# A change to a kernel

A Trainium2 kernel in raw Bass. Each change is traced through the code before it is run; then its result is given, and at the end why.

## The inputs

From the reference program:

~~~python
D_MODEL = 2048
BATCH = 1
SEQ = 256
DEPTH = 1
N_MIXERS = 2
HEAD_DIM = 128
GDN_QK_HEADS = D_MODEL // HEAD_DIM
GDN_V_HEADS = 2 * GDN_QK_HEADS
GDN_CONV = 4
GDN_CHUNK = 64
GDN_DQK = GDN_QK_HEADS * HEAD_DIM
GDN_DV = GDN_V_HEADS * HEAD_DIM
GDN_CONV_CH = 2 * GDN_DQK + GDN_DV
GDN_IN = GDN_CONV_CH + GDN_DV + 2 * GDN_V_HEADS
NSA_Q_HEADS = D_MODEL // HEAD_DIM
NSA_KV_HEADS = NSA_Q_HEADS // 4
NSA_GROUP = NSA_Q_HEADS // NSA_KV_HEADS
N_BRANCH = 3
CMP_LEN = 32
CMP_STRIDE = 16
SLC_LEN = 64
SLC_TOP = 16
WINDOW = 512
NSA_QBLOCK = 64
NSA_DQ = NSA_Q_HEADS * HEAD_DIM
NSA_DKV = NSA_KV_HEADS * HEAD_DIM
NSA_IN = NSA_DQ + 6 * NSA_DKV + NSA_Q_HEADS * N_BRANCH
_FF_RAW = -(-8 * D_MODEL // 3)
D_FF = -(-_FF_RAW // 256) * 256
ROPE_THETA = 10000.0
POS_OFFSET_MAX = 32768
LN_EPS = 1e-5
NORM_EPS = 1e-6
ALPHA_DN = (2 * DEPTH) ** 0.25
BETA_DN = (8 * DEPTH) ** -0.25
CHUNK = 64
CONV_WIDTH = D_MODEL
CONV_K = 3
SSM_WIDTH = D_MODEL // 2
SSM_GROUP = 16
SSM_STATE = 64
def setup_inputs(seed=0):
    out = dict(first_inputs(seed))
    for name, value in second_inputs(seed + 1).items():
        if name != "x":
            out[name + "_2"] = value
    return out
def setup_inputs(seed=0):
    import zlib
    import numpy as np
    out = dict(_drawn_inputs(seed))
    spreads = {}
    factors = {'mod_b': 4.884,
     'ln_b': 3.617,
     'gdn_norm_w': 3.353,
     'norm_g_2': 5.887,
     'a_re_2': 64.0,
     'a_im_2': 64.0,
     'log_dt_2': 64.0,
     'b_re_2': 64.0,
     'b_im_2': 64.0,
     'c_re_2': 64.0,
     'c_im_2': 64.0,
     'b_glu_2': 200.0,
     'final_g_2': 22.039,
     'd_skip_2': 4.817,
     'w_glu_2': 7.005,
     'w_out_b_2': 4.262}
    for name, (base, spread) in spreads.items():
        noise = np.random.default_rng([zlib.crc32(name.encode()), seed]).standard_normal(out[name].shape)
        drawn = base * np.exp(spread * noise) if base else spread * noise
        out[name] = __import__('jax').numpy.asarray(drawn.astype(out[name].dtype))
    for name, factor in factors.items():
        out[name] = (out[name] * factor).astype(out[name].dtype)
    return out
~~~

## The kernel

This version passes the check below. Parts that the changes do not touch are left out, as marked.

~~~python
import math
from contextlib import ExitStack
import concourse.bass as bass
import concourse.mybir as mybir
F32 = mybir.dt.float32
F32R = mybir.dt.float32r
ALU = mybir.AluOpType
ACT = mybir.ActivationFunctionType
P = 128
T = 256
TT = T // P
D = 2048
KD = D // P
NH = 32
NQK = 16
NIT = NQK // 2
VH = 4
# ... lines 18 to 26 left out
V_MODB, V_C, V_FG = 0, 96, 112
# ... lines 28 to 33 left out
PEO = order("ssq", "rows", "gram", "ktok", "t2", "x2", "tx2", "u2", "x4", "tx4", "u4", "x8",
            "tx8", "u8", "x16", "tx16", "u16", "x32", "tx32", "u32", "x64", "ux64", "v0", "md0", "s", "o0", "r",
            "qs", "v1", "o1", "md1")
VO = order("qn", "qkn", "dt", "lt", "lm", "at", "tc", "uc", *[f"{a}{s}" for s in LEVELS for a in ("x", "t")],
           "x64", "u64", "md0", "o0", "rhs1", "o1", "oz", "md1", "on", "og")
AO = order("rnq", "rn", "exp", "kg", "vtok", "z", *[f"u{s}" for s in LEVELS], "v0", "s", "qs", "v1", "qkv", "rstd")
# ... lines 40 to 42 left out
NCH = 24
N_GDN = NCH * (NIT + 1)
RING = 3
# ... lines 46 to 55 left out
CK_O = CK_LAST + 20
CK_END = CK_O + 32
AHEAD = 3
W_GDN = 128 * (NIT + 1)
def out_chunk(t):
# ... lines 61 to 67 stand in the diff
    return sum(32 if chunk_of(g, m)[0] == 0 else 16 for m in range(n % 4, n + 1, 4))
C_V, C_BG, C_CG, C_ZA, C_U, C_ZB, C_GA, C_GB = 0, 2048, 4096, 6144, 8192, 9216, 10240, 12288
MAGIC = 12582912.0
LN2_HI = 0.693359375
LN2_LO = math.log(2.0) - LN2_HI
# ... lines 73 to 95 stand in the diff
        def sb(name, shape, dt=F32):
            return ctx.enter_context(nc.sbuf_tensor(name, shape, dt))
        def sem(name):
            return ctx.enter_context(nc.semaphore(name))
        ident = sb("ident", [P, P])
# ... lines 101 to 105 left out
        vc = sb("vc", [P, 640])
        cwv = vc[:, V_CW:V_CW + 256].rearrange("p (a t) -> p a t", a=4)
        identc = masks[:, 5, 0:64]
        pick2 = masks[0:2 * NH, 5, 64:64 + NH]
        modt = sb("modt", [P, 96])
        cst = sb("cst", [P, 4])
        sc1p = sb("sc1p", [P, KD])
        condt = sb("condt", [P, KD])
        x_at = nc.sbuf_base
        xT = sb("xT", [P, KD, T])
        h_at = nc.sbuf_base
        sb("hT", [P, KD, T])
# ... lines 118 to 133 left out
        oT = take(NH, T)
        xtok = oT[:, 0:16, :].rearrange("p a b -> p (a b)").rearrange("p (t n) -> p t n", t=TT)
        vstage = oT[:, 16:19, :].rearrange("p a b -> p (a b)")[:, 0:640].rearrange("p (t n) -> p t n", t=5)
        mw = [take(4, 512) for _ in range(2)]
# ... lines 138 to 155 left out
        mod_at.append(at[0])
# ... lines 157 to 166 left out
        tk = take(7, NH)
# ... lines 168 to 175 left out
        wm = [arena[:, o:o + 2048].rearrange("p (k n) -> p k n", n=512) for o in mod_at] + mw
        gx = take(4, T)
        cstage = gx[0:KD, 0, 0:P]
# ... lines 179 to 181 left out
        NWB = KD * 64
        wb = [nc.alloc_sbuf_tensor_at(f"wb{p}", [P, NWB], F32R, offset=arena_at + 4 * n)
              for p, n in (("h", tb_at), ("l", db_at))]
        def split(name, off, n):
            return [over(f"{name}{p}", arena_at + 4 * (off + i * n * T), n, T) for i, p in enumerate("hl")]
        ring = lambda i: wr[:, i, :].rearrange("p (k n) -> p k n", n=512)
        wraw = [ring(i) for i in range(4)]
        A1 = NH * T
        B1 = A1 + TT * D
        B2 = B1 + 8192
        o_s = [over("oh", x_at, NH, T), over("ol", arena_at, NH, T)]
        h_s = [over("hh", h_at, KD, T), over("hl", x_at, KD, T)]
        res = arena[:, A1:B1].rearrange("p (t n) -> p t n", t=TT)
        at[0] = 0
        hg_s = split("hg", 0, 4)
# ... lines 197 to 216 left out
        cols = take(3, KD)
# ... lines 218 to 292 left out
        pg = [ctx.enter_context(nc.psum_tensor(f"pg{i}", [P, 1024], F32)) for i in range(2)]
        pd = [ctx.enter_context(nc.psum_tensor(f"pd{i}", [P, 1024], F32)) for i in range(2)]
# ... lines 295 to 300 left out
        s_mod = [sem(f"s_mod{i}") for i in range(6)]
# ... lines 302 to 304 left out
        s_mc = sem("s_mc")
# ... lines 306 to 309 left out
        s_pk = sem("s_pk")
        s_mt = sem("s_mt")
        s_h1, s_h2, s_h3 = sem("s_h1"), sem("s_h2"), sem("s_h3")
# ... lines 313 to 327 left out
        s_a0 = sem("s_a0")
# ... lines 329 to 407 left out
        mod_w = A["mod_w"][0].rearrange("(k p) n -> p k n", p=P)
# ... lines 409 to 414 left out
        w_gu = A["ffn_w_gu"][0].rearrange("(k p) n -> p k n", p=P)
        w_down = A["ffn_w_down"][0].rearrange("(k p) n -> p k n", p=P)
        block = ctx.enter_context(nc.Block())
        @block.sync
        def _(sp):
# ... lines 420 to 429 stand in the diff
                dst, k = wraw[c % 4], slice(2 * kp, 2 * kp + 2)
                if grp == 0:
                    sp.dma_start(dst[:, :, 0:256], w_in[:, k, bass.ds(g * 256 + GQ, 256)]).then_inc(s_w[c % 4], 16)
                    sp.dma_start(dst[:, :, 256:512], w_in[:, k, bass.ds(g * 256 + GK, 256)]).then_inc(s_w[c % 4], 16)
                else:
                    sp.dma_start(dst, w_in[:, k, bass.ds(g * 512 + (GV if grp == 1 else GZ), 512)]).then_inc(s_w[c % 4], 16)
            for kind, n in LOADS:
                if kind == "chunk":
                    gdn_load(0, n)
                elif kind == "mod":
                    mod_load(n)
                else:
                    sp.dma_start(xtok, A["x"][0].rearrange("(t p) n -> p t n", p=P)).then_inc(s_x, 16)
            with sp.Fori(0, NIT - 1) as j:
                for c in range(NCH):
                    gdn_load(j + 1, c)
            for c in range(NCH):
                sp.wait_ge(s_low, NIT * NCH + (c + 1))
                g, k = c // 12, slice(2 * (c % 12), 2 * (c % 12) + 2)
                for i in range(2 if c < 8 else 1):
                    n = 256 if c < 8 else 512
                    col = 512 * g + 256 * i
                    sp.dma_start(wraw[c % 4][:, :, 256 * i:256 * i + n], w_out[:, k, col:col + n])\
                        .then_inc(s_w[c % 4], 16)
            def load(j, per, c, src):
                if isinstance(j, int) and c < 4:
                    sp.wait_ge(s_low, N_GDN + c + 1)
                sp.wait_ge(s_lc, j * per + (c + 1))
                sp.dma_start(wraw[c % 4], src).then_inc(s_w[c % 4], 16)
            def loads(j, per, c, w, first, n, cols=0):
                for t in range(n):
                    src = w[:, 2 * t:2 * t + 2, first:]
                    load(j, per, c + t, src[:, :, bass.ds(cols, 512)])
# ... lines 463 to 466 left out
            for half in range(2):
                for g in range(2):
                    loads(0, 0, 4 * half + 2 * g, w_out[:, 24 + 4 * half:28 + 4 * half, :], 512 * g, 2)
            for g in range(2):
                loads(0, 0, 8 + 16 * g, w_out, 512 * (g + 2), 16)
            loads(0, 0, CK_FF, w_gu, 0, 8)
            loads(0, 0, CK_FF + 8, w_gu, FF, 8)
            with sp.Fori(0, KF // 4 - 1) as j:
                loads(j, 24, CK_FB, w_gu, 512, 8, j * 512)
                down_loads(j, 24, CK_FB + 8, j)
                loads(j, 24, CK_FB + 16, w_gu, FF + 512, 8, j * 512)
            down_loads(0, 0, CK_FD, KF // 4 - 1)
            with sp.Fori(0, 2) as j:
                loads(j, 16, CK_HYB, w_in2, C_U, 8, j * 512)
                loads(j, 16, CK_HYB + 8, w_in2, C_ZB, 8, j * 512)
            with sp.Fori(0, 4) as j:
                for g, col in enumerate((C_V, C_CG, C_ZA, C_BG)):
                    loads(j, 32, CK_MIX + 8 * g, w_in2, col, 8, j * 512)
            loads(0, 0, CK_GA, w_in2, C_GA, 8)
            for i in range(2):
                loads(0, 0, CK_GLU + 4 * i, w_glu, 512 * i, 4)
            for n in range(4):
                c = CK_TAIL + 28 * n
                loads(0, 0, c, w_in2, C_GB + 512 * n, 8)
                loads(0, 0, c + 8, w_oa, 512 * n, 8)
                loads(0, 0, c + 16, w_ob, 512 * n, 4)
                if n < 3:
                    loads(0, 0, c + 20, w_in2, C_GA + 512 * (n + 1), 8)
            for g in range(4):
                loads(0, 0, CK_O + 8 * g, w_o, 512 * g, 8)
            for i in range(2 * TT):
                sp.wait_ge(s_fin, i + 1)
                t, half = i // 2, slice((i % 2) * 1024, (i % 2 + 1) * 1024)
                sp.dma_start(out[0, t * P:(t + 1) * P, half], res[:, t, half]).then_inc(s_out, 16)
            sp.wait_ge(s_out, 32 * TT)
        @block.gpsimd
        def _(pool):
            link, restart = chain(pool, s_gg)
            def mod_load(base, t):
                pool.wait_ge(s_acc, base + (t - 1))
                k = t % 4
                pool.dma_start(mw[t % 2], mod_w[:, 4 * k:4 * k + 4, bass.ds(base * 128 + (t // 4) * 512, 512)])\
                    .then_inc(s_mw[t % 2], 16)
            def low(g, c):
                pool.wait_ge(s_hi, g * NCH + (c + 1))
                nc.gpsimd.tensor_tensor(wl[c % RING][:], wraw[c % 4], wh[c % RING][:].bitcast(F32), ALU.subtract)\
# ... lines 513 to 516 left out
            with nc.allow_non_contiguous_dma("gate weights"):
                pool.dma_start(wba.rearrange("p (k n) -> p k n", k=KD), w_in[:, :, GB:GB + 64]).then_inc(s_wba, 16)
                pool.dma_start(alog[0:NH, 0:1], A["gdn_a_log"].rearrange("a h -> h a")).then_inc(s_wba, 16)
                pool.dma_start(alog[0:NH, 1:2], A["gdn_dt_bias"].rearrange("a h -> h a")).then_inc(s_wba, 16)
# ... lines 521 to 537 left out
            def batch(it, last=False):
                restart()
                rows = gcT[0:2 * NH, 0:P].unsqueeze(1).broadcast_to([2 * NH, VH, P])
                pick = pick2[:, bass.ds(it * VH, VH)].unsqueeze(2).broadcast_to([2 * NH, VH, P])
                nc.gpsimd.tensor_tensor(rowm[0:2 * NH], rows, pick, ALU.mult).then_inc(s_g, 1)
# ... lines 543 to 548 left out
                if not last:
                    for t in range(RING):
# ... lines 551 to 555 left out
            for t in range(21, NCH):
                low(0, t)
            for t in range(RING):
# ... lines 559 to 604 left out
            def row_load(dst, src, sem):
                pool.dma_start(dst, src.unsqueeze(0).broadcast_to([P, D])).then_inc(sem, 16)
# ... lines 607 to 628 left out
        @block.tensor
        def _(pe):
            def tr(dst, src):
                n = src.shape[0]
                return nc.tensor.transpose(dst, src, ident[0:n, 0:n])
            pe.wait_ge(s_cst, 1)
            pe.wait_ge(s_c, 16)
            tr(pd[1][:, 0:KD], cstage).then_inc(s_p0, 1)
            def mod_part(t):
# ... lines 638 to 644 stand in the diff
                m.then_inc(s_md, 1)
            def mod_cols(s):
                pe.wait_ge(s_mr, s + 1)
                for q in range(4):
                    m = nc.tensor.matmul(pd[0][:, q:q + 1], acc[:, s % 2, q * P:(q + 1) * P], sel, start=True, stop=True)
                m.then_inc(s_cs, 1)
            pe.wait_ge(s_a0, A0["cond"])
            mod_part(0)
            mod_part(1)
            pe.wait_ge(s_vec, 16 * N_VEC)
            for t, n in enumerate(V_ROWS):
                dst = pd[0][:, 512 + t * P:512 + t * P + n] if t < 4 else pd[1][:, 512:512 + n]
                m = tr(dst, vstage[0:n, t, :])
            m.then_inc(s_p0, 1)
            pe.wait_ge(s_x, 16)
            for kt in range(KD):
                b = kt // 4
                if kt == 8:
                    pe.wait_ge(s_a0, A0["vec"])
                if kt == 12:
                    pe.wait_ge(s_a0, A0["x0"])
                for t in range(TT):
                    m = tr((pg[0], pg[1], pd[1], pg[0])[b][:, (kt % 4) * T + t * P:(kt % 4) * T + (t + 1) * P],
                           xtok[:, t, kt * P:(kt + 1) * P])
                if kt % 4 == 3:
                    m.then_inc(s_p0, 1)
            mod_part(2)
            mod_part(3)
# ... lines 673 to 679 stand in the diff
                first_g = isinstance(g, int) and g == 0
                grp, kp = chunk_of(g, c)
                if c == 0 and not first_g:
                    pe.wait_ge(s_cd, g * 2 - 1)
                if c == 8 and not first_g:
# ... lines 685 to 687 left out
                pe.wait_ge(s_low, g * NCH + (c + 5))
                bank, first, last = pg[grp % 2], kp == 0, kp == 7
                if first_g and grp == 2:
                    bank = pd[1]
                if grp == 2:
                    for t in range(TT):
                        for k in range(2):
                            for i, (x, w) in enumerate(((0, wh), (0, wl), (1, wh))):
                                m = nc.tensor.matmul(halves(bank)[:, t, :], h_s[x][:, 2 * kp + k, t * P:(t + 1) * P],
                                                     w[c % RING][:, k, :], skip_group_check=True,
                                                     start=(first and k == 0 and i == 0),
# ... lines 699 to 701 left out
                    m.then_inc(s_pk, 1)
                    return
                for n in range(4):
                    if c == 0 and not first_g and n % 2 == 0:
                        pe.wait_ge(s_zo, 2 * g - 1 + n // 2)
                    for k in range(2):
                        for i, (w, x) in enumerate(((wh, 0), (wh, 1), (wl, 0))):
                            m = nc.tensor.matmul(bank[:, n * T:(n + 1) * T], w[c % RING][:, k, n * P:(n + 1) * P],
                                                 h_s[x][:, 2 * kp + k, :], skip_group_check=True,
                                                 start=(first and k == 0 and i == 0 and n % 2 == 0),
                                                 stop=(last and k == 1 and i == 2))
                m.then_inc(s_pk, 1)
            def ochunk(c):
                if c == 12:
                    pe.wait_ge(s_cd, NIT * 2)
                pe.wait_ge(s_low, NIT * NCH + (c + 5))
# ... lines 718 to 720 left out
                for h in range(TT):
                    if c == 0:
                        pe.wait_ge(s_zo, 2 * NIT - 1 + h)
                    for k in range(2):
                        for i, (x, w) in enumerate(((0, wh), (0, wl), (1, wh))):
                            m = nc.tensor.matmul(halves(pg[g])[:, h, :], o_s[x][:, 2 * kp + k, h * P:(h + 1) * P],
                                                 w[c % RING][:, k, :], skip_group_check=True,
# ... lines 728 to 734 stand in the diff
                                             skip_group_check=True)
# ... lines 736 to 745 stand in the diff
                        gchunk(0, n)
                    elif kind == "mod":
                        mod_part(n)
                    else:
                        mod_cols(n)
            def gate_flip_rows():
                pe.wait_ge(s_v0, V0["gc"])
                for t, (row, w) in enumerate(((3, 0), (3, 1), (2, 0), (2, 1), (0, 0))):
                    m = tr(pd[0][:, 512 + t * NH:512 + (t + 1) * NH], gx[0:NH, row, w * P:(w + 1) * P])
# ... lines 755 to 757 left out
            def delta(it):
                bp, bv, ba, bg = it * len(PEO), it * len(VO), it * len(AO), it * len(GO)
                def V(name): pe.wait_ge(s_v, bv + VO[name])
                def Ac(name): pe.wait_ge(s_a, ba + AO0 + AO[name])
                pe.wait_ge(s_sq1, it + 1)
# ... lines 763 to 769 stand in the diff
                m.then_inc(s_pe, 1)
                yield
                pe.wait_ge(s_g, bg + GO["rowm"])
                for n in range(2):
                    V(("qn", "qkn")[n])
                    r = slice(NH * n, NH * (n + 1))
# ... lines 776 to 798 left out
                def block(bank, half, i):
                    col = 512 * (i // 4) + 64 * (i % 4)
                    return bank[64 * half:64 * half + 64, col:col + 64]
# ... lines 802 to 806 left out
                def flip_blocks(bank, src, at):
                    for n in range(8):
                        for b in range(2):
                            r = slice(64 * b, 64 * b + 64)
                            m = nc.tensor.matmul(block(bank, b, slot(n)), src[r, at(n), :], ident[r, r],
# ... lines 812 to 814 left out
                for h in range(VH):
                    col = 512 * (h // 2) + 256 + P * (h % 2)
                    m = tr(pd[0][:, col:col + P], vT[:, h, P:T])
# ... lines 818 to 820 left out
                def x_step(s):
                    if s == 64:
                        for n in range(8):
                            m = nc.tensor.matmul(block(pd[par], n % 2, n // 2), lTb[0:64, n, 64:P], Tc[0:64, n, :],
                                                 start=True, stop=True)
                    else:
                        for b, n in each_block():
                            r = slice(64 * b, 64 * b + 64)
                            m = nc.tensor.matmul(block(pd[par], *crossed(s, b, n)), lTb[r, n, r], Tc[r, n, :],
# ... lines 830 to 835 left out
                for s in LEVELS:
# ... lines 837 to 843 left out
                    for b, n in each_block():
                        half, i = crossed(s, b, n)
                        r = slice(64 * half, 64 * half + 64)
                        m = nc.tensor.matmul(block(pd[par], b, slot(n)), Uc[r, i, :], Xc[r, i, :], start=True, stop=True)
# ... lines 848 to 854 left out
                    else:
                        for n in range(8):
                            for b in range(2):
                                r = slice(64 * b, 64 * b + 64)
# ... lines 859 to 870 left out
                for n in range(8):
                    r = slice(64 * (n % 2), 64 * (n % 2) + 64)
# ... lines 873 to 954 left out
            def chunk(j, per, c, bank, act, k0, first, last):
# ... lines 956 to 1047 left out
            row_of(pd[1], 5 * KD + 8).then_inc(s_pp, 1)
# ... lines 1049 to 1064 left out
            tgroup(0, 0, CK_FF, pg[0], h_s, 8, lambda t: pe.wait_ge(s_hn, 1 + t // 2))
# ... lines 1066 to 1081 left out
            group(0, 16, CK_HYB, pg[0], h_s, 8, lambda t: pe.wait_ge(s_hn, 5 + t // 2))
# ... lines 1083 to 1121 left out
            for j in range(4):
                for t in range(32):
# ... lines 1124 to 1139 left out
                    tchunk(j, 32, CK_MIX + t, pg[(t // 8) % 2], h_s, 2 * (t % 8), t % 8 == 0, t % 8 == 7)
# ... lines 1141 to 1145 left out
            tgroup(0, 0, CK_GA, pg[0], h_s, 8, lambda t: gate_flip(3) if t == 2 else None)
# ... lines 1147 to 1150 left out
            def tail(j, per, c, n, last=False, first=False):
                pe.wait_ge(s_gb, n + 1)
                tgroup(j, per, c, pd[1], h_s, 8)
                pe.wait_ge(s_m, n + 1)
                tgroup(j, per, c + 8, pd[0], ya_s, 8, (lambda t: pe.wait_ge(s_yal, t // 2 + 1)) if first else None)
                pe.wait_ge(s_ms, n + 1)
                if first:
                    pe.wait_ge(s_yg, 2)
                tgroup(j, per, c + 16, pg[1], yg_s, 4)
                if not last:
                    pe.wait_ge(s_gate, n + 1)
                    tgroup(j, per, c + 20, pg[0], h_s, 8, lambda t: mixed_flip(n) if t == 2 else None)
# ... lines 1163 to 1169 left out
            tail(0, 0, CK_TAIL, 0, first=True)
# ... lines 1171 to 1183 left out
        @block.scalar
        def _(act):
# ... lines 1186 to 1188 left out
            with nc.allow_non_contiguous_dma("small vectors"):
                rows = []
                def vrow(col, src):
                    n = src.shape[0]
                    tile, r = col // P, col % P
                    assert r + n <= P
                    rows.append((vstage[r:r + n, tile, :], src))
                one = lambda a: a.rearrange("(r c) -> r c", c=P)
                vrow(V_MODB, one(A["mod_b"][0]))
# ... lines 1198 to 1209 left out
                assert len(rows) == N_VEC
                for dst, src in rows:
                    act.dma_start(dst, src).then_inc(s_vec, 16)
            nc.scalar.preload_act_table_set("silu_and_others")
            act.wait_ge(s_p0, 1)
            a(condt[:], pd[1][:, 0:KD], ACT.Silu).then_inc(s_a0, 1)
            act.wait_ge(s_p0, 2)
            a(vc[:, 0:512], pd[0][:, 512:1024], ACT.Copy).then_inc(s_a0, 1)
            a(vc[:, 512:V_DSK + 8], pd[1][:, 512:V_DSK + 8], ACT.Copy).then_inc(s_a0, 1)
            def mod_row(s):
                act.wait_ge(s_md, 4 * (s + 1))
                a(acc[:, s % 2, :], pd[0][:, 0:512], ACT.Copy).then_inc(s_mr, 1)
            for b in range(4):
                act.wait_ge(s_p0, 3 + b)
                a(xT[:, 4 * b:4 * b + 4, :].rearrange("p a b -> p (a b)"), (pg[0], pg[1], pd[1], pg[0])[b][:], ACT.Copy)\
                    .then_inc(s_a0, 1)
            act.wait_ge(s_wba, 48)
            for w in range(2):
                m = a(gate_cols(wb[0][:], w), gate_cols(wba, 1 - w), ACT.Copy)
            m.then_inc(s_wb1, 1)
            mod_row(0)
            def gh(g, c):
                act.wait_ge(s_w[c % 4], g * 128 + gdn_bytes(g, c))
                act.wait_ge(s_pk, g * NCH + (c + 1))
# ... lines 1234 to 1250 stand in the diff
                link(a(aT[0:NH], pd[0][0:NH, 512:512 + T], ACT.Identity, bias=alog[0:NH, 1:2]))
                link(a(bT[0:NH], aT[0:NH], ACT.Abs))
                nc.scalar.preload_act_table_set("natural_log_exp_and_others")
                link(a(bT[0:NH], bT[0:NH], ACT.Exp, scale=-1.0))
                a(bT[0:NH], bT[0:NH], ACT.Ln, bias=cst[0:NH, 3:4]).then_inc(s_a0, 1)
                a(alog[0:NH, 2:3], alog[0:NH, 0:1], ACT.Exp).then_inc(s_a0, 1)
            def gate_tokens():
# ... lines 1258 to 1268 stand in the diff
                    a(pend[:, grp * 4 + n, :], pg[grp][:, n * T:(n + 1) * T], ACT.Copy,
                      scale=cwc[:, 3, grp * 4 + n:grp * 4 + n + 1]).then_inc(s_cv, 1)
            def z_out(g, half):
                first_g = isinstance(g, int) and g == 0
                if half == 0 and not first_g:
                    act.wait_ge(s_zh, g)
                else:
                    act.wait_ge(s_pk, g * NCH + (NCH + RING))
                cut = slice(512 * half, 512 * half + 512)
                a(zpend.rearrange("p a b -> p (a b)")[:, cut], (pd[1] if first_g else pg[0])[:, cut], ACT.Copy)\
                    .then_inc(s_zo, 1)
            def silu_qk(g):
                act.wait_ge(s_cd, g * 2 + 1)
                a(qk.rearrange("p a b -> p (a b)"), pend[:, 0:4, :].rearrange("p a b -> p (a b)"), ACT.Silu).then_inc(s_qk, 1)
# ... lines 1283 to 1288 left out
            def delta(it, more):
# ... lines 1290 to 1296 left out
                act.wait_ge(s_v0, V0["tok"])
                a(tkc, tk[:, :, bass.ds(it * VH, VH)], ACT.Copy)
                PEw("ssq")
                link(a(pd[0][:], pd[0][:], ACT.Ln, bias=cst[:, 0:1]))
                a(pd[0][:, 0:512], pd[0][:, 0:512], ACT.Exp, scale=-0.5, bias=cst[:, 2:3]).then_inc(s_a, 1)
                a(pd[0][:, 512:1024], pd[0][:, 512:1024], ACT.Exp, scale=-0.5).then_inc(s_a, 1)
                if more:
                    a(cwc[:, :, 0:2], cwv[:, :, bass.ds(it * 2 + 2, 2)], ACT.Copy)
                    a(cwc[:, :, 2:4], cwv[:, :, bass.ds(it * 2 + 18, 2)], ACT.Copy)
                    a(cwc[:, :, 4:8], cwv[:, :, bass.ds(it * 4 + 36, 4)], ACT.Copy)
                yield
                V("dt")
                a(dTb.rearrange("p a b -> p (a b)"), dTb.rearrange("p a b -> p (a b)"), ACT.Exp).then_inc(s_a, 1)
                yield
                PEw("ktok")
                for h in range(VH):
                    a(kg0[:, h, :], pd[0][:, (h // 2) * P:(h // 2 + 1) * P], ACT.Copy, scale=tkc[:, 6, h:h + 1])
                a(vtok[:, 0:VH, :].rearrange("p a b -> p (a b)"), pd[0][:, 512:1024], ACT.Copy).then_inc(s_a, 1)
                yield
                V("tc")
                a(vtok[:, VH:8, :].rearrange("p (a b) t -> p a (b t)", a=2),
                  pd[0][:].rearrange("p (a c) -> p a c", a=2)[:, :, 256:512], ACT.Copy).then_inc(s_a, 1)
# ... lines 1319 to 1322 left out
                for s in LEVELS:
                    PEw(f"u{s}")
                    if s < 32:
                        a(four(Uc).rearrange("p b m t -> p m b t"),
                          pd[par][:, 0:512].rearrange("p (m b t) -> p m b t", b=2, t=64), ACT.Copy).then_inc(s_a, 1)
                    else:
                        for b in range(2):
                            r = slice(64 * b, 64 * b + 64)
                            a(Ub[r, :, r], pd[par][r, 0:512].rearrange("p (n t) -> p n t", t=64), ACT.Copy)
                        a(Uc[0:64, 0:4, :], pd[par][0:64, 512:768].rearrange("p (n t) -> p n t", t=64), ACT.Copy)\
# ... lines 1333 to 1336 left out
                for h in range(VH):
                    m = a(vn0[:, h, :], pd[0][:, h * P:(h + 1) * P], ACT.Copy, scale=tkc[:, 2, h:h + 1])
# ... lines 1339 to 1341 left out
                a(Sb.rearrange("p a b -> p (a b)"), pd[1][:, 0:512], ACT.Copy).then_inc(s_a, 1)
                yield
                PEw("qs")
                for h in range(VH):
                    m = a(ob[:, VH + h, :], pd[0][:, 512 + h * P:512 + (h + 1) * P], ACT.Copy, scale=tkc[:, 4, h:h + 1])
# ... lines 1347 to 1350 left out
                PEw("v1")
                for h in range(VH):
                    m = a(vn1[:, h, :], pd[1][:, h * P:(h + 1) * P], ACT.Copy, scale=tkc[:, 3, h:h + 1])
                m.then_inc(s_a, 1)
                if more:
                    silu_qk(it + 1)
                    silu_v(it + 1)
                else:
                    act.wait_ge(s_a, it * len(AO) + AO0 + AO["v1"])
# ... lines 1360 to 1369 left out
                    o_high(0)
                squares(VH + 2, 2)
                link(a(rstd, ssq, ACT.Ln, scale=1.0 / P, bias=cst[:, 0:1]))
                a(rstd, rstd, ACT.Exp, scale=-0.5).then_inc(s_a, 1)
                yield
# ... lines 1375 to 1391 stand in the diff
                    if t < 6 and not taps:
                        o_high(t + 1)
                    if t < 22:
                        gh(j + 1, t + 2)
                    elif taps:
                        gh(j + 2, t - 22)
                    else:
                        act.wait_ge(s_pk, N_GDN + t - 21)
                        high(0, 0, t - 22)
                    if t == 8 and taps:
                        tap(j + 1, 0)
                    if t == 16 and taps:
                        tap(j + 1, 1)
                    if t in STEP_AT:
                        next(steps)
                for _ in steps:
                    pass
            def turn(j, more=None):
                if more:
                    more()
                gh(j + 2, 2)
            def high(j, per, c):
                act.wait_ge(s_w[c % 4], j * (4 * per) + (W_GDN + 16 * (c // 4 + 1)))
                act.wait_ge(s_ck, j * per + (c + 1))
                a(wh[c % 4][:], wraw[c % 4], ACT.Copy).then_inc(s_hc, 1)
# ... lines 1417 to 1424 left out
            def o_high(i):
                k = slice(4 * i, 4 * i + 4)
                a(fl(o_s[0][:, k, :]), fl(oT[:, k, :]), ACT.Copy).then_inc(s_oh, 1)
# ... lines 1428 to 1433 left out
            act.wait_ge(s_pk, N_GDN + 3)
# ... lines 1435 to 1437 left out
            def ga1_out():
                act.wait_ge(s_pp, 1)
                a(ga1_row[:, 0:1024], pd[0][:], ACT.Copy, bias=1.0)
                a(ga1_row[:, 1024:D], pd[1][:], ACT.Copy, bias=1.0).then_inc(s_ap, 1)
            def prep0():
                act.wait_ge(s_pp, 2)
                a(fl(prm[:, 0:3, :]), pd[0][:, 0:3 * PAIRS], ACT.Copy).then_inc(s_ap, 1)
                act.wait_ge(s_pp, 3)
                a(BC[:, :, 3, :], pd[1][:].rearrange("p (t s) -> p t s", s=P), ACT.Copy, scale=-1.0).then_inc(s_ap, 1)
            def prep1():
                act.wait_ge(s_pp, 4)
                a(BC[:, :, 2, :], pd[0][:].rearrange("p (t s) -> p t s", s=P), ACT.Copy).then_inc(s_ap, 1)
# ... lines 1450 to 1454 left out
            def prep3():
                act.wait_ge(s_pp, 5)
                for c in range(2):
                    a(BC[:, :, c, :], pd[c][:].rearrange("p (t s) -> p t s", s=P), ACT.Copy).then_inc(s_ap, 1)
            stream(0, 0, 0, CK_FF, {3: ga1_out, 15: prep0, 19: prep1, 24: prep2, 38: prep3})
            act.wait_ge(s_pp, 6)
            a(ga2_row[:, 0:1024], pg[0][:], ACT.Copy, bias=1.0)
            a(ga2_row[:, 1024:D], pd[1][:], ACT.Copy, bias=1.0).then_inc(s_ap, 1)
            def inv_std(n):
# ... lines 1464 to 1466 left out
                a(rs[:, 0:TT], rs[:, 0:TT], ACT.Exp, scale=-0.5).then_inc(s_rs, 1)
# ... lines 1468 to 1493 left out
            def squares_2(n):
# ... lines 1495 to 1497 left out
                if i == 0:
                    link(a(ssq1[:, t:t + 1], ssq2[:, t, 0:1], ACT.Identity, scale=1.0 / D, bias=cst[:, 0:1]))
                    return
                link(a(rs[:, TT + t:TT + t + 1], ssq2[:, t, 1:2], ACT.Ln, scale=1.0 / D, bias=ssq1[:, t:t + 1]))
                a(rs[:, TT + t:TT + t + 1], rs[:, TT + t:TT + t + 1], ACT.Exp, scale=-0.5).then_inc(s_rs, 1)
            def inverse_out():
                act.wait_ge(s_rr, 1)
                a(rbc, pd[0][:, 0:T], ACT.Copy).then_inc(s_rb, 1)
# ... lines 1506 to 1508 left out
            def again_high(c):
                act.wait_ge(s_hu, c + 1)
                used(1, 16, CK_HYB + 9 + 2 * c)
                a(fl(h_s[0][:, 4 * c:4 * c + 4, :]), fl(hq[c]), ACT.Copy).then_inc(s_hv, 1)
# ... lines 1513 to 1516 left out
            def out_v(j):
                used(j, 32, CK_MIX + 7)
                a(fl(cgb), pg[0][:], ACT.Copy).then_inc(s_cg, 1)
            def last_tap(j):
                act.wait_ge(s_vf, j + 1)
                act.wait_ge(s_ya, j + 1)
                for n in range(4):
                    col = bass.ds(j * 4 + (V_CW2 + 2 * KD + n), 1)
                    m = a(cvb[:, n, :], pg[1][:, n * T:(n + 1) * T], ACT.Copy, scale=vc[:, col])
# ... lines 1526 to 1543 left out
            def out_glu(i):
                used(0, 0, CK_GLU + 4 * i + 3)
                for n in range(4):
                    k = 4 * i + n
                    m = a(glu[:, k, :], (pg[1], pd[1])[i][:, n * T:(n + 1) * T], ACT.Sigmoid,
                          bias=vc[:, V_BGLU + k:V_BGLU + k + 1])
                m.then_inc(s_glu, 1)
            def ya_high(c):
                act.wait_ge(s_yg, 2)
                a(fl(ya_s[0][:, 4 * c:4 * c + 4, :]), fl(yaT[:, 4 * c:4 * c + 4, :]), ACT.Copy).then_inc(s_yah, 1)
# ... lines 1554 to 1572 left out
            link(a(rs[:, 0:TT], mv[:, :, 0], ACT.Ln, scale=1.0 / D, bias=cst[:, 0:1]))
            a(rs[:, 0:TT], rs[:, 0:TT], ACT.Exp, scale=-0.5).then_inc(s_rs, 1)
        @block.vector
        def _(dve):
            v = nc.vector
            link, restart = chain(dve, s_vv)
            stt = v.scalar_tensor_tensor
# ... lines 1580 to 1601 stand in the diff
                v.tensor_tensor(wl[n % RING][:], wraw[n % 4], wh[n % RING][:].bitcast(F32), ALU.subtract)\
                    .then_inc(s_low, 1)
            def mod_half(base, t, half):
                if half == 0:
                    dve.wait_ge(s_mw[t % 2], base * 8 + (16 * (t // 2 + 1) - 8 * 32))
                for k in range(2 * half, 2 * half + 2):
                    kk = (t % 4) * 4 + k
                    dst = acc[:, (t // 4) % 2, :]
                    if kk == 0:
                        m = v.tensor_scalar(dst, mw[t % 2][:, k, :], condt[:, kk:kk + 1], None, ALU.mult)
                    else:
                        m = stt(out=dst, in0=mw[t % 2][:, k, :], scalar=condt[:, kk:kk + 1], in1=dst,
# ... lines 1614 to 1619 left out
            def gate_weights():
                dve.wait_ge(s_wb1, 1)
                for w in range(2):
                    m = v.tensor_tensor(gate_cols(wb[1][:], w), gate_cols(wba, 1 - w), gate_cols(wb[0][:].bitcast(F32), w),
                                        ALU.subtract)
                m.then_inc(s_wb2, 1)
            dve.sem_inc(s_low, 4)
            dve.sem_inc(s_acc, 32)
            dve.wait_ge(s_cst, 1)
            v.tensor_reduce(sel, ident[:].rearrange("p (a b) -> p a b", b=32)[:, :, 0], mybir.AxisListType.X, ALU.add)\
                .then_inc(s_sel, 1)
            restart()
            dve.wait_ge(s_a0, A0["vec"])
# ... lines 1633 to 1640 stand in the diff
            v.tensor_copy(identc[64:P], ident[64:P, 64:P])
# ... lines 1642 to 1656 stand in the diff
                    if sh == 1:
                        dve.wait_ge(s_cv, g * 8 + 4 * grp + 4)
                    for n in range(4):
                        tile = grp * 4 + n
                        m = stt(out=pend[:, tile, sh:T], in0=pg[grp][:, n * T:(n + 1) * T - sh],
                                scalar=cwc[:, 3 - sh, tile:tile + 1], in1=pend[:, tile, sh:T],
                                op0=ALU.mult, op1=ALU.add)
                    if sh < 3:
                        link(m)
                    else:
                        m.then_inc(s_cd, 1)
                    yield
            def squares(it):
# ... lines 1670 to 1675 stand in the diff
            link(stt(out=gxv(1), in0=aT[0:NH], scalar=0.0, in1=bT[0:NH], op0=ALU.max, op1=ALU.add))
            link(v.tensor_scalar(gxv(1), gxv(1), alog[0:NH, 2:3], -1.0, ALU.mult, ALU.mult))
            link(v.memset(gxv(0), 1.0))
            for c in range(TT):
                link(v.tensor_tensor_scan(gx[0:NH, 3, c * P:(c + 1) * P], gx[0:NH, 0, c * P:(c + 1) * P],
                                          gx[0:NH, 1, c * P:(c + 1) * P], 0.0, ALU.mult, ALU.add))
# ... lines 1682 to 1689 stand in the diff
            dve.wait_ge(s_a0, A0["tok"])
            v.tensor_scalar(tk[:, 5, :], tk[:, 4, :], -1.0, None, ALU.mult).then_inc(s_v0, 1)
            def delta(it, mods):
                bp, ba, bv = it * len(PEO), it * len(AO), it * len(VO)
                def PEw(name): dve.wait_ge(s_pe, bp + PEO[name])
# ... lines 1695 to 1701 left out
                PEw("rows")
# ... lines 1703 to 1718 left out
                for b in range(2):
                    r = slice(64 * b, 64 * b + 64)
# ... lines 1721 to 1785 left out
            def mod_sum(it, i):
                v.tensor_reduce(modt[:, bass.ds(it * 8 + 32 + 4 * i, 4)],
# ... lines 1788 to 1802 left out
            def iteration(j):
                steps = delta(j, True)
                for t in range(18):
                    next(steps, None)
                    if t == 5:
                        first = conv(j + 1, 0)
# ... lines 1809 to 1869 left out
            def split_up(n, tmp):
                for c in range(4):
                    dve.wait_ge(s_hx, 4 * n + c + 1)
                    parts(h_s, slice(4 * c, 4 * c + 4), tmp[c % len(tmp)]).then_inc(s_hn, 1)
# ... lines 1874 to 1957 left out
            def beside(t):
# ... lines 1959 to 1970 left out
                g, _, last = out_chunk(t)
# ... lines 1972 to 2143 left out
            def gelu_parts():
# ... lines 2145 to 2147 left out
                parts(yb_s, slice(0, 8), yb).then_inc(s_yl, 1)
# ... lines 2149 to 2218 left out
~~~

## The check

Each version is built for the chip and then run in the instruction-level simulator with its race detector on. The run must end, and the outputs must be finite and agree with the reference within bounds. A version can fail by a data race, a semaphore race, a deadlock, NaN or inf, wrong values, a read of memory that it has not written, or a refusal by the build. The simulator fills memory that was never written with NaN and refuses most reads of bytes that still belong to an earlier tile.

## Change 1, to the kernel above

~~~diff
--- before.py
+++ after.py
@@ -61,7 +61,8 @@
     if t < 8:
         return t // 2 % 2, 12 + 2 * (t // 4) + t % 2, t in (5, 7)
     return 2 + (t - 8) // 16, (t - 8) % 16, (t - 8) % 16 == 15
-FIRST = [(g, k) for k in range(8) for g in range(3)]
+FIRST = [(g, i) for i in range(2) for g in range(3)] + [(g, 2 * c + i) for c in range(1, 4) for g in range(3) for i in range(2)]
+HIDDEN = [slice(0, 2), slice(2, 4), slice(4, 8), slice(8, 12), slice(12, 16)]
 def chunk_of(g, n):
     return FIRST[n] if isinstance(g, int) and g == 0 else (n // 8, n % 8)
 def gdn_bytes(g, n):
@@ -73,23 +74,22 @@
 TURN = (6.28125, 0.0019350051879882812, 2 * math.pi - 6.28125 - 0.0019350051879882812)
 AO0 = 1
 N_CST = 1 + 4 + 1 + 1 + 6
-A0 = {"cond": 1, "vec": 3, "x0": 4, "x3": 7, "beta": 8, "sp": 10, "tok": 13}
+A0 = {"cond": 1, "vec": 3, "x0": 4, "x3": 7, "beta": 8, "sp": 10, "rows": 12, "tok": 14}
 V0 = {"cw": 1, "gc": 2, "tok": 3}
-def opening_order():
-    first = [[("mod", 0), ("mod", 1), ("x", 0), ("mod", 2), ("mod", 3), ("chunk", 0), ("mod", 4), ("mod", 5)]]
-    for b in range(8):
-        n, t = 3 * b, 4 * b + 6
-        first.append(([("chunk", n)] if b else []) + [("mod", t), ("chunk", n + 1), ("mod", t + 1), ("chunk", n + 2),
-                                                     ("mod", t + 2), ("mod", t + 3)])
-    loads = [(kind, n) for block in first for kind, n in block if kind != "mod" or n < 32]
-    work = []
-    for b in range(8):
-        n, t = 3 * b, 4 * b + 6
-        block = [("chunk", n), ("mod", t), ("mod", t + 1), ("chunk", n + 1), ("cols", b + 1), ("chunk", n + 2),
-                 ("mod", t + 2), ("mod", t + 3)]
-        work.append([(kind, n) for kind, n in block if (kind != "mod" or n < 32) and (kind != "cols" or n < 8)])
-    return work, loads
-OPENING, LOADS = opening_order()
+MOD_SEQ = [c + 4 * i for c in range(4) for i in range(2)]
+def parse(text):
+    kinds = {"m": "mod", "c": "chunk", "v": "cols", "x": "x"}
+    return [(kinds[w[0]], int(w[1:] or 0)) for w in text.split()]
+OPENING = [parse(text) for text in (
+    "c0 m5 c1 m6 m7 c2 v1 m8 m9",
+    "m10 m11 c3 v2 m12 m13 m14 m15 c4 v3 c5 m16 m17",
+    "c6 m18 c7 m19 c8 v4 c9 m20 m21 m22 m23 c10 v5 c11 m24 m25",
+    "c12 m26 m27 c13 v6 c14 m28 m29 m30 m31 c15 v7 c16 c17",
+    "c18 c19 c20 c21 c22 c23")]
+LOADS = parse(
+    "m0 m1 x m2 m3 c0 m4 c1 m5 m6 c2 m7 m8 m9 m10 c3 m11 m12 m13 c4 m14 m15 c5 m16 m17 "
+    "c6 m18 c7 m19 c8 c9 m20 m21 m22 c10 m23 c11 m24 m25 "
+    "c12 m26 c13 m27 c14 m28 m29 m30 c15 m31 c16 c17 c18 c19 c20 c21 c22 c23")
 def build(nc, A, out):
     ctx = ExitStack()
     with ctx:
@@ -420,10 +420,13 @@
             def mod_load(t):
                 if t >= 6:
                     sp.wait_ge(s_md, t - 5)
-                k, col = 4 * (t % 4), 256 * (t // 4)
-                for i in range(2):
-                    sp.dma_start(wm[t % 6][:, :, 256 * i:256 * i + 256],
-                                 mod_w[:, k:k + 4, D * i + col:D * i + col + 256]).then_inc(s_mod[t % 6], 16)
+                k, ch, dst = 4 * (t % 4), MOD_SEQ[t // 4], wm[t % 6]
+                if t < 8:
+                    col = 256 * (t // 4)
+                    sp.dma_start(dst[:, :, 0:256], mod_w[:, k:k + 4, col:col + 256]).then_inc(s_mod[t % 6], 16)
+                    sp.dma_start(dst[:, :, 256:512], mod_w[:, k:k + 4, D + col:D + col + 256]).then_inc(s_mod[t % 6], 16)
+                else:
+                    sp.dma_start(dst, mod_w[:, k:k + 4, ch * 512:(ch + 1) * 512]).then_inc(s_mod[t % 6], 16)
             def gdn_load(g, c):
                 sp.wait_ge(s_low, g * NCH + (c + 1))
                 grp, kp = chunk_of(g, c)
@@ -638,7 +641,7 @@
                 s, k = t // 4, 4 * (t % 4)
                 if t % 4 == 0 and s >= 1:
                     pe.wait_ge(s_mc, s)
-                pe.wait_ge(s_mod[t % 6], 32 * (t // 6 + 1))
+                pe.wait_ge(s_mod[t % 6], 16 * sum(2 if m < 8 else 1 for m in range(t % 6, t + 1, 6)))
                 for i in range(4):
                     m = nc.tensor.matmul(pd[0][32 * i:32 * i + 32, 0:512], condt[:, k + i:k + i + 1].broadcast_to([P, 32]),
                                          wm[t % 6][:, i, :], start=(k == 0), stop=(k == 12))
@@ -673,7 +676,6 @@
             pe.wait_ge(s_sel, 1)
             mod_cols(0)
             mod_part(4)
-            mod_part(5)
             pe.sem_inc(s_pk, RING)
             pe.sem_inc(s_ck, 4)
             def gchunk(g, c):
@@ -728,7 +730,7 @@
                                                  start=(kp == 0 and k == 0 and i == 0), stop=False)
                 m.then_inc(s_pk, 1)
             def gate_sums(c):
-                for k in range(2 * c, 2 * c + 2):
+                for k in range(HIDDEN[c].start, HIDDEN[c].stop):
                     for i, (a, x) in enumerate(((0, 0), (0, 1), (1, 0))):
                         m = nc.tensor.matmul(pd[0][0:2 * NH, 512:512 + T], wb[a][:, k * 64:(k + 1) * 64], h_s[x][:, k, :],
                                              start=(k == 0 and i == 0), stop=(k == KD - 1 and i == 2),
@@ -736,10 +738,10 @@
                 return m
             pe.wait_ge(s_cst, N_CST)
             pe.wait_ge(s_wb2, 1)
-            for c in range(8):
+            for c in range(5):
                 pe.wait_ge(s_h3, c + 1)
                 m = gate_sums(c)
-                if c == 7:
+                if c == 4:
                     m.then_inc(s_p0, 1)
                 for kind, n in OPENING[c]:
                     if kind == "chunk":
@@ -763,7 +765,7 @@
                 if it:
                     pe.wait_ge(s_v, bv - len(VO) + VO["md1"])
                 else:
-                    pe.wait_ge(s_a0, A0["tok"])
+                    pe.wait_ge(s_a0, A0["rows"])
                 for n in range(2):
                     m = nc.tensor.matmul(pd[0][:, n * 512:(n + 1) * 512], ones[:], sqb[:, n * 512:(n + 1) * 512],
                                          start=True, stop=True)
@@ -1234,17 +1236,15 @@
                 a(wh[c % RING][:], wraw[c % 4], ACT.Copy).then_inc(s_hi, 1)
             def h_high(c):
                 act.wait_ge(s_h1, c + 1)
-                a(h_s[0][:, 2 * c:2 * c + 2, :].rearrange("p a b -> p (a b)"),
-                  xT[:, 2 * c:2 * c + 2, :].rearrange("p a b -> p (a b)"), ACT.Copy).then_inc(s_h2, 1)
-            h_high(0)
-            for c in range(7):
-                gh(0, 3 * c)
-                gh(0, 3 * c + 1)
-                mod_row(c + 1)
-                gh(0, 3 * c + 2)
-                h_high(c + 1)
-            for n in range(21, NCH):
+                k = HIDDEN[c]
+                a(h_s[0][:, k, :].rearrange("p a b -> p (a b)"), xT[:, k, :].rearrange("p a b -> p (a b)"), ACT.Copy)\
+                    .then_inc(s_h2, 1)
+            for n in range(21):
+                if n in (0, 3, 6, 12, 18):
+                    h_high((0, 3, 6, 12, 18).index(n))
                 gh(0, n)
+                if n in (2, 3, 4, 9, 10, 14, 16):
+                    mod_row((2, 3, 4, 9, 10, 14, 16).index(n) + 1)
             def gate_logs():
                 act.wait_ge(s_p0, 7)
                 a(gx[0:NH, 2, :], pd[0][NH:2 * NH, 512:512 + T], ACT.Sigmoid).then_inc(s_a0, 1)
@@ -1258,11 +1258,14 @@
                 act.wait_ge(s_p0, 8)
                 act.wait_ge(s_v0, V0["gc"])
                 a(tk[:, 0:4, :].rearrange("p a b -> p (a b)"), pd[0][:, 512:512 + 4 * NH], ACT.Copy).then_inc(s_a0, 1)
-                a(tk[:, 4, :], pd[0][:, 512 + NH:512 + 2 * NH], ACT.Exp).then_inc(s_a0, 1)
-                a(tk[:, 6, :], pd[0][:, 512 + 4 * NH:512 + 5 * NH], ACT.Exp).then_inc(s_a0, 1)
+                a(tk[:, 6, :], pd[0][:, 512 + 4 * NH:512 + 5 * NH], ACT.Copy).then_inc(s_a0, 1)
+            def gate_decays():
+                act.wait_ge(s_a0, A0["rows"])
+                a(tk[:, 4, :], tk[:, 1, :], ACT.Exp).then_inc(s_a0, 1)
+                a(tk[:, 6, :], tk[:, 6, :], ACT.Exp).then_inc(s_a0, 1)
             def tap(g, grp):
                 if isinstance(g, int) and g == 0:
-                    act.wait_ge(s_pk, 22 + grp + RING)
+                    act.wait_ge(s_pk, 20 + 2 * grp + RING)
                 else:
                     act.wait_ge(s_pk, g * NCH + (8 * (grp + 1) + RING))
                 for n in range(4):
@@ -1375,17 +1378,21 @@
             STEP_AT = (1, 2, 3, 6, 7, 9, 11, 13, 15, 17, 19, 20, 21, 22, 23)
             act.wait_ge(s_v0, V0["cw"])
             gate_logs()
+            gh(0, 21)
+            gh(0, 22)
+            tap(0, 0)
+            gh(0, 23)
+            tap(0, 1)
             gh(1, 0)
-            tap(0, 0)
+            silu_qk(0)
             gh(1, 1)
-            tap(0, 1)
             z_out(0, 0)
             z_out(0, 1)
             gh(1, 2)
-            silu_qk(0)
+            gate_tokens()
             silu_v(0)
             nc.scalar.preload_act_table_set("natural_log_exp_and_others")
-            gate_tokens()
+            gate_decays()
             def beside(j, taps=True):
                 steps = delta(j, taps)
                 for t in range(1, 24):
@@ -1580,22 +1587,28 @@
             def mod_column(s):
                 dve.wait_ge(s_cs, s + 1)
                 both = lambda x: x.rearrange("p (i k) -> p i k", i=2)
-                k = slice(2 * s, 2 * s + 2)
-                v.tensor_tensor(both(modt[:, 0:2 * KD])[:, :, k], both(pd[0][:, 0:4]),
-                                both(vc[:, V_MODB:V_MODB + 2 * KD])[:, :, k], ALU.add).then_inc(s_mc, 1)
+                i = 4 * MOD_SEQ[s]
+                if s < 2:
+                    k = slice(2 * s, 2 * s + 2)
+                    m = v.tensor_tensor(both(modt[:, 0:2 * KD])[:, :, k], both(pd[0][:, 0:4]),
+                                        both(vc[:, V_MODB:V_MODB + 2 * KD])[:, :, k], ALU.add)
+                else:
+                    m = v.tensor_tensor(modt[:, i:i + 4], pd[0][:, 0:4], vc[:, V_MODB + i:V_MODB + i + 4], ALU.add)
+                m.then_inc(s_mc, 1)
             def hidden_first(c):
-                dve.wait_ge(s_mc, c + 1)
-                v.tensor_scalar(sc1p[:, 2 * c:2 * c + 2], modt[:, KD + 2 * c:KD + 2 * c + 2], 1.0, None, ALU.add)\
+                k = HIDDEN[c]
+                dve.wait_ge(s_mc, k.stop // 2)
+                v.tensor_scalar(sc1p[:, k], modt[:, KD + k.start:KD + k.stop], 1.0, None, ALU.add)\
                     .then_inc(s_mt, 1)
                 dve.wait_ge(s_mt, c + 1)
                 if c == 0:
                     dve.wait_ge(s_a0, A0["x3"])
-                for k in range(2 * c, 2 * c + 2):
+                for k in range(k.start, k.stop):
                     m = v.tensor_scalar(xT[:, k, :], xT[:, k, :], sc1p[:, k:k + 1], modt[:, k:k + 1], ALU.mult, ALU.add)
                 m.then_inc(s_h1, 1)
             def hidden_low(c):
                 dve.wait_ge(s_h2, c + 1)
-                x4, h4, l4 = (b[:, 2 * c:2 * c + 2, :].rearrange("p a b -> p (a b)") for b in (xT, h_s[0], h_s[1]))
+                x4, h4, l4 = (b[:, HIDDEN[c], :].rearrange("p a b -> p (a b)") for b in (xT, h_s[0], h_s[1]))
                 v.tensor_tensor(l4, x4, h4.bitcast(F32), ALU.subtract).then_inc(s_h3, 1)
             def first_low(n):
                 dve.wait_ge(s_hi, n + 1)
@@ -1633,8 +1646,10 @@
             link(v.tensor_copy(cwc[:, :, 0:2], cwv[:, :, 0:2]))
             link(v.tensor_copy(cwc[:, :, 2:4], cwv[:, :, 16:18]))
             v.tensor_copy(cwc[:, :, 4:8], cwv[:, :, 32:36]).then_inc(s_v0, 1)
+            gate_weights()
             mod_column(0)
-            gate_weights()
+            hidden_first(0)
+            hidden_low(0)
             dve.wait_ge(s_cst, N_CST)
             v.tensor_copy(m1t[64:P, 0:64], m1t[64:P, 64:P])
             v.tensor_copy(identc[0:64], ident[0:64, 0:64])
@@ -1642,15 +1657,29 @@
             for n in range(2):
                 v.tensor_copy(pick2[NH * n:NH * (n + 1)], ident[NH * n:NH * (n + 1), NH * n:NH * (n + 1)])
             link(v.tensor_copy(masks[64:P, 0:5, 0:64], masks[64:P, 0:5, 64:P]))
-            hidden_first(0)
-            hidden_low(0)
-            for c in range(7):
-                first_low(3 * c)
-                first_low(3 * c + 1)
-                first_low(3 * c + 2)
-                mod_column(c + 1)
+            first_low(0)
+            first_low(1)
+            first_low(2)
+            mod_column(1)
+            hidden_first(1)
+            hidden_low(1)
+            first_low(3)
+            mod_column(2)
+            first_low(4)
+            first_low(5)
+            mod_column(3)
+            for c in range(1, 4):
                 hidden_first(c + 1)
                 hidden_low(c + 1)
+                first_low(6 * c)
+                first_low(6 * c + 1)
+                first_low(6 * c + 2)
+                if c < 3:
+                    first_low(6 * c + 3)
+                    mod_column(2 * c + 2)
+                    first_low(6 * c + 4)
+                    first_low(6 * c + 5)
+                    mod_column(2 * c + 3)
             dve.wait_ge(s_cst, N_CST)
             def conv(g, grp):
                 for sh in range(1, 4):
@@ -1670,6 +1699,8 @@
                 dve.wait_ge(s_qk, it + 1)
                 fq = qk.rearrange("p a b -> p (a b)")
                 v.tensor_tensor(sqb, fq, fq, ALU.mult).then_inc(s_sq1, 1)
+            for _ in conv(0, 0):
+                pass
             dve.wait_ge(s_a0, A0["sp"])
             v.memset(Ub[64:P, :, 0:64], 0.0)
             gxv = lambda r: gx[0:NH, r, :]
@@ -1682,8 +1713,6 @@
             v.tensor_copy(gx[NH:2 * NH, 3, 0:P], gx[0:NH, 3, P:T])
             v.tensor_scalar(gx[0:NH, 0, 0:P], gx[0:NH, 3, 0:P], -1.0, gx[0:NH, 3, P - 1:P], ALU.mult, ALU.add)\
                 .then_inc(s_v0, 1)
-            for _ in conv(0, 0):
-                pass
             squares(0)
             for _ in conv(0, 1):
                 pass
~~~

### Trace

1. The hunks in order.
- `FIRST` is rewritten and `HIDDEN` added: this changes `chunk_of(0, n)`, hence `gdn_bytes(0, n)` and `s_w`.
- `A0` gains `rows`, and `tok` moves to 14. `MOD_SEQ`, `OPENING` and `LOADS` are written out.
- `mod_load`: one DMA per part from t = 8 on (`s_mod`).
- PE: the `s_mod` wait is recounted; `mod_part(5)` moves into `OPENING`; `gate_sums` has five slices; `delta` waits on `A0["rows"]`.
- ACT: the `h_high`, `gh`, `mod_row` order; `gate_tokens` is split; `tap` waits change; `gh(0, 21..23)` moves after `gate_logs`.
- DVE: `mod_column`, `hidden_first` and `hidden_low` follow the new slices; the low/column order changes; `conv(0, 0)` moves earlier.

2. Values of `FIRST`. n = 0..5 gives (0,0),(1,0),(2,0),(0,1),(1,1),(2,1). Then c = 1 gives 6:(0,2), 7:(0,3), 8:(1,2), 9:(1,3), 10:(2,2), 11:(2,3). The last six are 18:(0,6), 19:(0,7), 20:(1,6), 21:(1,7), 22:(2,6), 23:(2,7). All 24 pairs occur once, kp ascends within each group, and `first`/`last` stay right. Group 0 ends at n = 19 and group 1 at 21, so `20 + 2 * grp + RING` = 23 and 25 matches the `s_pk` counts with the preset of 3.

3. Does the opening's mod order hold? `MOD_SEQ` = [0,4,1,5,2,6,3,7]. Strips 0 and 1 each load 256 shift and 256 scale columns, covering k 0..3 of both. Strip 2 fills `modt[:, 4:8]`, strip 3 `modt[:, 20:24]`. `hidden_first(2)` takes k 4..7 and waits `s_mc` ≥ 4, which both strips meet; `hidden_first(4)` waits for 8. Closed.

4. `s_mod` counts. Slot 0 holds parts 0, 6, 12: 2 + 2 + 1 DMAs, so part 12 waits for 80, and 80 is what arrives. Slot 1 part 7 waits for 64, which arrives. A reload waits `s_md` ≥ t - 5, so an earlier part in the slot has been consumed. Closed.

5. Does the new opening lock? PE block 1 waits `s_h3` ≥ 2, needing columns 0 and 1; `v1` is in block 0. Block 2 waits ≥ 3, needing four columns; `v3` follows c4 in block 1. ACT runs `mod_row(3)` after `gh(0,4)`, and m12..m15 precede c4. A middle trip: DVE runs `first_low(15)` before `mod_column(6)`. `gh(0,15)` needs `s_pk` ≥ 16, i.e. c12 done, and c12 precedes v6 on PE. Load c15 follows m30, which needs `s_md` ≥ 25, i.e. m24, in block 2. The last: `mod_row(7)` follows `gh(0,16)`, which needs c13; m28 needs `s_mc` ≥ 7, which `mod_column(6)` gives. `first_low(17)` needs c14, which is before v7. Block 4 needs eight columns, and v7 comes before it. No cycle in the opening.

6. `s_w` in group 0. The load increments `s_w[c % 4]` by 32 where grp == 0 (two DMAs) and by 16 otherwise. `gh` waits `g * 128 + gdn_bytes(g, c)`. For g = 0 the sum follows `FIRST`, so each wait agrees with its own slot's loads. The base `g * 128` for g = 1 assumes that every slot has received 128 after 24 chunks. Is this still so?
- The old `FIRST` put group 0 at n = 0,3,6,9,12,15,18,21, slots 0,3,2,1,0,3,2,1: two per slot, 4·16 + 2·32 = 128 each.
- The new one puts group 0 at n = 0,3,6,7,12,13,18,19, slots 0,3,2,3,0,1,2,3.
- Slot 0: two, 128. Slot 1: only n = 13, 5·16 + 32 = 112. Slot 2: two, 128. Slot 3: three (3, 7, 19), 3·16 + 3·32 = 144.

7. Consequence in slot 1. For g = 1, `chunk_of` gives `n // 8`, so c = 1 is group 0 and its load adds 32: 112 + 32 = 144. `gh(1, 1)` waits for 128 + `gdn_bytes(1, 1)` = 128 + 32 = 160. Could another increment arrive? The next slot 1 load is chunk 5 of g = 1. `sp.wait_ge(s_low, g * NCH + (c + 1))` asks for 30. `s_low` starts at 4 by `dve.sem_inc(s_low, 4)`, so 26 lows are needed, including that of chunk 25, which is g = 1, c = 1. Pool's `low` waits `s_hi` ≥ 26, and the 26th `s_hi` comes from `gh(1, 1)` itself. SP issues in program order and stands at that load, so nothing later can feed `s_w[1]`. The cycle is closed: ACT at 160 against 144, SP at 30 against at most 29, Pool at 26 against 25.

8. Is `gh(1, 1)` reached? Before it ACT runs `gate_logs`, `gh(0,21)`, `gh(0,22)`, `tap(0,0)`, `gh(0,23)`, `tap(0,1)`, `gh(1,0)`, `silu_qk(0)`. `gh(0,22)` needs `s_pk` ≥ 23, c19 done. `tap(0,1)` needs c21, whose low Pool makes after `gh(0,21)`. `gh(1,0)` is on slot 0, where 128 + 32 = 160 really arrives. `silu_qk(0)` waits `s_cd` ≥ 1, from `conv(0, 0)`, which now runs before DVE's `sp` wait and needs only `tap(0,0)` and earlier work. All are met.

9. Slot 3 has the opposite error: for c = 3 the wait is 160 while the slot already stands at 144, so one of that chunk's two DMAs would satisfy it, or a mix of increments from both. The Trainium skill (DMA bandwidth and descriptors) says only the full count shows all data landed. That would be a race on `wraw[3]`, but `gh(1, 3)` stands after `gh(1, 1)` and `gh(1, 2)` on ACT and is never reached.

10. Remaining places. `A0`: the `tk` copies are increments 11 and 12, the two exps 13 and 14, so `rows` = 12 and `tok` = 14 agree. `gate_decays` waits 12 before it reads `tk`. `conv(0,0)` reads `pg[0]`; g = 1 c = 0 on PE waits `s_cd` ≥ 1 before overwriting that bank, and groups 1 and 2 use `pg[1]` and `pd[1]`. The column reads of `pd[0]` are guarded by `s_mc`. `gate_weights` ahead of `mod_column(0)` waits `s_wb1`, which ACT raises before `mod_row(0)`. No earlier fault shows.

11. Weighing. The slot 1 shortfall of 16 is arithmetic and holds on every schedule; the slot 3 surplus lies behind it. The forecast is that ACT stops for ever at `gh(1, 1)`, SP and Pool wait behind it, and the run ends as a deadlock.

Verdict before the run: it deadlocks (chance of passing: 2 in 100).

### Result

The version deadlocked.

~~~text
DeadlockException: Deadlock detected!
simulate(): machine quiescent with 43 timeline(s) still parked — deadlock:
  core 0 I-15856: parked on SemWait { wait: SyncWait { sync_type: semaphore, id: 105, ant_name: Some("s_w1"), wait_mode: sem_ge_imm, wait_value: Some(160), wait_reg: None }, receive_overhead_ns: 4 }
  core 0 I-1628: parked on SemWait { wait: SyncWait { sync_type: semaphore, id: 122, ant_name: Some("s_hi"), wait_mode: sem_ge_imm, wait_value: Some(26), wait_reg: None }, receive_overhead_ns: 35 }
  core 0 I-17982: parked on SemWait { wait: SyncWait { sync_type: semaphore, id: 145, ant_name: Some("s_a0"), wait_mode: sem_ge_imm, wait_value: Some(14), wait_reg: None }, receive_overhead_ns: 7 }
  core 0 I-20828: parked on SemWait { wait: SyncWait { sync_type: semaphore, id: 123, ant_name: Some("s_low"), wait_mode: sem_ge_reg, wait_value: None, wait_reg: Some("SP_tmp_273") }, receive_overhead_ns: 0 }
  core 0 I-3126: parked on SemWait { wait: SyncWait { sync_type: semaphore, id: 136, ant_name: Some("s_zo"), wait_mode: sem_ge_imm, wait_value: Some(1), wait_reg: None }, receive_overhead_ns: 29 }
[cut]
~~~

## Trying a fix

Steps 6 and 7 found it: `s_w1` stays at 144 below 160, `s_hi` misses 26, and SP's `s_low` wait follows. The rewritten `FIRST` must give every slot two group 0 chunks; moving (0, 1) from n = 3 to n = 5 does, also curing step 9.

~~~diff
--- before.py
+++ after.py
@@ -62,5 +62,5 @@
         return t // 2 % 2, 12 + 2 * (t // 4) + t % 2, t in (5, 7)
     return 2 + (t - 8) // 16, (t - 8) % 16, (t - 8) % 16 == 15
-FIRST = [(g, i) for i in range(2) for g in range(3)] + [(g, 2 * c + i) for c in range(1, 4) for g in range(3) for i in range(2)]
+FIRST = [(g, 0) for g in range(3)] + [(g, 1) for g in (1, 2, 0)] + [(g, 2 * c + i) for c in range(1, 4) for g in range(3) for i in range(2)]
 HIDDEN = [slice(0, 2), slice(2, 4), slice(4, 8), slice(8, 12), slice(12, 16)]
 def chunk_of(g, n):
~~~

Group 0 then stands at n = 0, 5, 6, 7, 12, 13, 18, 19, on slots 0, 1, 2, 3, 0, 1, 2, 3, so each slot receives 128. Chunks 3 to 5 still use only kp = 1, and the ends 19 and 21 keep both `tap` waits right. The risk is a second fault behind `gh(1, 1)`, perhaps in left-out lines around the moved gate work; the printed waits there appear consistent. Chance of passing: 80 in 100.

The patched version passed the check.

The run confirms that `FIRST` was the only fault that this check meets; the patched version was not run on a chip. The patch cures the fault: all four slots total 128 before g = 1 begins, and no wait is added or taken away; the counts that `gh` waits for in g = 0 are computed from `FIRST` and follow it. It gives up only the place of (0, 1), which comes after (1, 1) and (2, 1); the new slices, orders and split gate work stay. No other printed place needs mending.

## Why change 1 failed

The rule is the code's own arithmetic. The base `g * 128` in `gh` assumes that each of the four slots gains 128 per 24 chunks. A slot has six chunks, worth 32 where `grp == 0` and 16 otherwise, so it needs exactly two of group 0. The old `FIRST` had group 0 at every third n, which gave two per slot. A chip would hang as well (not run), because every load that could supply the missing 16 stands behind the wait itself.

The trace in hindsight. The forecast was right and reached the real cause. Steps 6 and 7 decided it, and step 8 showed that ACT gets as far as the wait that is never met.

The surplus in step 9 is correct by count but was never reached; the patched version lacks it. Its pass also bears out that the opening and the moved gate work hold no further fault that the check finds. Step 8 rests partly on PE and Pool lines left out between the printed ones.

To carry over. When a reordered load list feeds a ring of semaphores whose later waits start from a fixed base such as `g * 128`, sum the increments of each slot over the whole list and compare every slot with that base, even where the waits inside the list are computed from it.
